# A change to a kernel

A Trainium2 kernel in Tile. Each change is traced through the code before it is run; then its result is given, and at the end why.

## The inputs

From the reference program:

~~~python
D_MODEL = 1024
BATCH = 1
SEQ = 256
DEPTH = 1
HEAD_DIM = 64
ATTN_HEADS = 8
ATTN_WIDTH = ATTN_HEADS * HEAD_DIM
ROPE_DIM = HEAD_DIM // 4
ROPE_THETA = 500000.0
DILATED_PATTERNS = ((128, 1), (512, 4), (2048, 16))
HG_HEADS = 4
HG_EXPAND = 128
HG_VDIM = 128
HG_KDIM = HG_HEADS * HG_EXPAND
HG_WIDTH = HG_HEADS * HG_VDIM
HG_CHUNK = 64
MIX_WIDTH = ATTN_WIDTH + HG_WIDTH
IN_SIZES = (ATTN_WIDTH, ATTN_WIDTH, ATTN_WIDTH, HG_KDIM, HG_KDIM, HG_WIDTH, HG_WIDTH)
IN_COLS = sum(IN_SIZES)
D_FF = 2816
EPS = 1e-6
NEG_INF = -1e30
DEPTH_2 = 2
CHUNK = 64
D_A = D_MODEL // 2
S5_H = 16
S5_G = D_A // S5_H
S5_P = 64
DT_MIN = 1e-3
DT_MAX = 1e-1
D_B = D_MODEL - D_A
POOL_WINDOWS = (2, 4, 8, 16)
POOL_GROUPS = len(POOL_WINDOWS)
POOL_C = D_B // POOL_GROUPS
SB_HEADS = 16
SB_HEAD_DIM = D_MODEL // SB_HEADS
SB_BLOCK = 128
N_EXPERTS = 16
N_EXPERT_GROUPS = 4
EXPERTS_PER_GROUP = N_EXPERTS // N_EXPERT_GROUPS
TOP_K = 2
D_EXPERT = 512
PLE_DIM = 256
LN_EPS = 1e-5
F32 = jnp.float32
def setup_inputs(seed=0):
    out = dict(first_inputs(seed))
    for name, value in second_inputs(seed + 1).items():
        if name != "x":
            out[name + "_2"] = value
    return out
def setup_inputs(seed=0):
    import zlib
    import numpy as np
    out = dict(_drawn_inputs(seed))
    spreads = {}
    factors = {'q_norm': 3.985,
     'k_norm': 4.227,
     's5_lambda_re_2': 64.0,
     's5_b_re_2': 3.438,
     'ffn2_norm': 3.438,
     's5_b_im_2': 6.584,
     's5_c_re_2': 2.778,
     's5_c_im_2': 3.234,
     'ln_ffn_g_2': 2.814,
     'ln_ffn_b_2': 2.954}
    for name, (base, spread) in spreads.items():
        noise = np.random.default_rng([zlib.crc32(name.encode()), seed]).standard_normal(out[name].shape)
        drawn = base * np.exp(spread * noise) if base else spread * noise
        out[name] = jnp.asarray(drawn.astype(out[name].dtype))
    for name, factor in factors.items():
        out[name] = (out[name] * factor).astype(out[name].dtype)
    return out
~~~

## The kernel

This version passes the check below. Parts that the changes do not touch are left out, as marked.

~~~python
from contextlib import ExitStack
import concourse.bass as bass
import concourse.tile as tile
from concourse import mybir
from concourse._compat import with_exitstack
F32 = mybir.dt.float32
F32R = mybir.dt.float32r
BF = mybir.dt.bfloat16
I32 = mybir.dt.int32
AF = mybir.ActivationFunctionType
OP = mybir.AluOpType
AX = mybir.AxisListType
P = 128
D = 1024
T = 256
DFF = 2816
NE = 16
DE = 512
CAP = 64
ALPHA = 4.0 ** 0.25
NEG = -1e30
C_ROPE, C_POOL, C_IOTA = 0, 32, 96
O_UNEG, O_LT, O_HG, O_LOW, O_CNT = 0, 128, 256, 384, 400
NCST, NONCE = 160, 784
V_HGO, V_PSC, V_LB0, V_LB1, V_D, V_LRE, V_LIM, V_LDT = 0, 1, 5, 9, 13, 17, 33, 49
V_G = 65
NVEC = 153
G_FFN1, G_MIX, G_FFN2 = 8, 9, 10
RING, RING3, H3 = 11, 13, 6
SPLIT = 832
PLE = (0, 0, 0, 2, 5, 8)
S5 = ("U0 U0 O0 O0 O1 O1 V0 V0 W0 W1 U1 U1 O2 O2 O3 O3 V1 V1 W2 W3 Y0 Y0 Y2 Y1 Y1 p0 p2 p3 P4 p1 Y2 Y3 "
      "Y3 G0 G1 G2 P5 P6 P7 G3 L0 L1 L2 L3 P0 P1")
MIX = ("q0 q0 q0 q0 q0 q1 q1 q1 q1 q1 A0 A1 A0 v0 A0 A1 v0 v0 v0 h0 A1 A0 h0 A0 h0 A1 A1 h0 f0 f0 A2 f0 "
       "f0 A2 d0 i0 A3 A2 A3 i0 A2 A2 A3 A3 A3 i0 i0 r0 g0 r0 r0 r0 g0 r0 g0 r0 g0 r0 P0 g0 P1 g0 P2 P3 "
       "P4 P5")
STICK = ("V0 V0 V0 V0 Q0 Q0 Q0 Q0 A0 Q1 Q1 A0 A1 Q1 A0 Q1 A1 A0 A1 A2 Q2 Q2 A1 A2 Q2 A3 A3 A2 Q2 A3 A2 A3 "
         "A4 V1 A5 V1 A4 V1 A4 V1 A5 A4 Q3 Q3 A5 Q3 Q3 A6 A5 P0 A7 P1 A6 P2 A6 P3 A7 A6 P4 A7 A7 P5")
@with_exitstack
def transformer_kernel(ctx: ExitStack, tc: tile.TileContext, A, out, stop=None):
    nc = tc.nc
    PE, V, S, G = nc.tensor, nc.vector, nc.scalar, nc.gpsimd
    cpool = ctx.enter_context(tc.tile_pool(name="cst", bufs=1))
    hpool = ctx.enter_context(tc.tile_pool(name="h", bufs=8))
    rpool = ctx.enter_context(tc.tile_pool(name="r", bufs=RING))
    xpool = ctx.enter_context(tc.tile_pool(name="x", bufs=4))
    qpool = ctx.enter_context(tc.tile_pool(name="q", bufs=9))
    mpool = ctx.enter_context(tc.tile_pool(name="m", bufs=1))
    spool = ctx.enter_context(tc.tile_pool(name="s", bufs=7))
    psum = ctx.enter_context(tc.tile_pool(name="ps", bufs=4, space=bass.MemoryType.PSUM))
    pacc = ctx.enter_context(tc.tile_pool(name="pa", bufs=4, space=bass.MemoryType.PSUM))
    def tl(pool, tag, cols, shape, dt, name, bufs=None):
# ... lines 53 to 56 left out
        t = pool.tile([P, cols], dt, tag=tag, name=name, bufs=bufs)
# ... lines 58 to 66 left out
    def H(shape, dt=F32, name="h"):
        return tl(hpool, "h", 1024, shape, dt, name)
    def M(shape, dt=F32, name="m", wide=None):
        if wide is None and cur["both"]:
            cur["m_n"] = (cur.get("m_n", -1) + 1) % (H3 + RING3)
            wide = cur["m_n"] >= H3
        if wide:
            return tl(mpool, "r3", 1024, shape, dt, name, RING3)
        return tl(mpool, "m", 1024, shape, dt, name, H3)
    cur["both"] = True
    def X(shape, dt=F32, name="x"):
        return tl(xpool, "x", 1024, shape, dt, name)
    def XH(shape, dt=F32, name="xh"):
        return tl(xpool, "xh", 1024, shape, dt, name)
    def Q(shape, dt=F32, name="q"):
        return tl(qpool, "q", 512, shape, dt, name)
    def SM(shape, dt=F32, name="s"):
        return tl(spool, "s", 64, shape, dt, name)
    def PT(shape, name="pt"):
        return tl(psum, "t", 512, shape, F32, name)
    def PA(shape, name="pa"):
        return tl(pacc, "a", 512, shape, F32, name)
    LEAD_FIRST = [G,V,V,G]
    LEAD_MIX, LEAD_FFN, LEAD_S5, LEAD_STICK = [G, V, V, V], [G, V, V, V], [G, G, G, G], [G,G]
    LEND = [X, XH] * 4 + [H] * 4
    def fb(ap):
        return ap.bitcast(F32)
    first = XH([P], name="first")
    vec = cpool.tile([P, NVEC], F32, name="vec")
    cst = cpool.tile([P, NCST], F32, name="cst")
# ... lines 97 to 110 left out
    cm05 = cpool.tile([P, 4], F32, name="cm05")
    G.memset(cm05, -0.5)
    qkn = cpool.tile([P, 144], F32, name="qkn")
    hgm = cpool.tile([P, P], mybir.dt.uint8, name="hgm")
    low = cpool.tile([P, 16], mybir.dt.uint8, name="low")
    identr = cpool.tile([P, P], F32R, name="identr")
    ident = fb(identr)
    G.tensor_copy(identr, first)
    mone = cpool.tile([P, 1], F32R, name="mone")
    uneg = cpool.tile([P, P], F32R, name="uneg")
    oneb = cpool.tile([P, 1], BF, name="oneb")
    ltb = cpool.tile([P, P], BF, name="ltb")
    rw = cpool.tile([P, 8, NE], F32, name="rw")
    def late_constants():
        once = M([O_CNT], name="once")
        for i in (G.dma_start(once, A["once"][:, :O_CNT]), G.dma_start(cst, A["cst"]), G.dma_start(qkn, A["qkn"].to_broadcast([P, 144])),
                  G.dma_start(rw, A["router_w"])):
            after(i, cur["g"])
        G.tensor_copy(hgm, once[:, O_HG:O_HG + P])
        G.tensor_copy(low, once[:, O_LOW:O_LOW + 16])
        G.tensor_copy(uneg, once[:, O_UNEG:O_UNEG + P])
        G.memset(once[:, :1], -1.0)
        G.tensor_copy(mone, once[:, :1])
        G.memset(oneb, 1.0)
        G.tensor_copy(ltb, once[:, O_LT:O_LT + P])
    specs = []
    def rows(ap, r0, nr, c0, ncol):
        return ap[r0:r0 + nr * P, c0:c0 + ncol].rearrange("(k p) f -> p k f", p=P)
    def ffn_specs(n):
        w1, w3, w2 = A[n + "_w1"], A[n + "_w3"], A[n + "_w2"]
        for g in range(12):
            if g < 11:
                for w in (w1, w3):
                    for k in range(2):
                        specs.append(rows(w, k * 512, 4, g * 256, 256))
            if g > 0:
                for k in range(2):
                    specs.append(rows(w2, (g - 1) * 256 + k * P, 1, 0, 1024))
    def nat_specs(w, c0):
        for k in range(4):
            specs.append(rows(w, k * 256, 2, c0, 512))
    def tr_specs(w, c0):
        for k in range(2):
            specs.append(rows(w, k * 512, 4, c0, 256))
    def out_specs(w, nk=8):
        for k in range(nk):
            specs.append(rows(w, k * P, 1, 0, 1024))
# ... lines 158 to 178 left out
        def up(w, p):
            for k in range(4):
                for e in (2 * p, 2 * p + 1):
                    specs.append(rows(A[w][i, e], k * 256, 2, 0, 512))
# ... lines 183 to 208 left out
        def __init__(self):
            self.n, self.pos, self.tiles, self.loads = 0, 0, [], []
            self.ring, self.third, self.lent = 0, None, {}
        def slot(self, shape, name):
            if self.n in self.lent:
                return self.lent[self.n](shape, F32, name)
            self.ring += 1
            if self.third is not None and (self.ring - self.third - 1) % (RING + RING3) < RING3:
                return tl(mpool, "r3", 1024, shape, F32, name, RING3)
            return tl(rpool, "r", 1024, shape, F32, name)
        def depth(self):
            return RING + sum(n >= self.pos for n in self.lent) + (0 if self.third is None else RING3)
        def ahead(self, n):
            while self.n < min(len(specs), self.pos + n):
                ap = specs[self.n]
                t = self.slot([ap.shape[1], ap.shape[2]], f"w{self.n}")
                self.loads.append(nc.sync.dma_start(t, ap))
                self.tiles.append(t)
                self.n += 1
        def widen(self):
            self.third = self.ring
            cur["both"] = False
        def lend(self, slots, skip=0):
            self.lent.update((self.n + skip + i, slot) for i, slot in enumerate(slots))
            self.ahead(self.depth() - 1)
        def next(self):
            self.pos += 1
            self.ahead(1 if self.n < self.pos else 0)
            t = self.tiles[self.pos - 1]
            self.ahead(self.depth() - 1)
            return t
    W = Stream()
# ... lines 241 to 243 left out
        hi, lo = XH(sh, F32R, "whi"), X(sh, F32R, "wlo")
# ... lines 245 to 263 left out
    def after(i, j):
        tc.add_manual_dep(i.ins, j.ins.name, mybir.DependencyInfo(
            mybir.DependencyClass.NoSync, mybir.DependencyReason.DATA), reason="order")
    def tables(name):
        i = S.preload_act_table_set(name)
        if "act" in cur:
            after(i, cur["act"])
    def split_to(hi, lo, src, scale=1.0):
        cur["act"] = S.activation(hi, src, AF.Copy if isinstance(scale, float) else AF.Identity, scale=scale)
        if isinstance(scale, float) and scale == 1.0:
            return V.tensor_tensor(lo, src, fb(hi), op=OP.subtract)
        return V.scalar_tensor_tensor(lo, src, scale, fb(hi), op0=OP.mult, op1=OP.subtract)
    def mm3(o, lh, ll, rh, rl, start, stop):
        PE.matmul(o, lh, rh, start=start, stop=False)
        PE.matmul(o, lh, rl, start=False, stop=False)
        PE.matmul(o, ll, rh, start=False, stop=stop)
    def mm(o, l, r, start=True, stop=True, **kw):
        PE.matmul(o, l, r, start=start, stop=stop, **kw)
    def rpow(o, i, eps):
        n = i.shape[-1]
        t = SM([n], name="rp")
        V.tensor_scalar(t, i, eps, None, op0=OP.add)
        cur["pow"] = G.tensor_tensor(o, t, cm05[:, :n], op=OP.pow)
    def rpow_wide(o, i, eps):
        x, t = SM([i.shape[-1]], name="rx"), SM([i.shape[-1]], name="rt")
        V.tensor_scalar(x, i, eps, None, op0=OP.add)
        S.activation(o, x, AF.Ln)
        S.activation(o, o, AF.Exp, scale=-0.5)
        V.tensor_tensor(t, o, o, op=OP.mult)
        V.scalar_tensor_tensor(t, t, -0.5, x, op0=OP.mult, op1=OP.mult)
        V.scalar_tensor_tensor(o, t, 1.5, o, op0=OP.add, op1=OP.mult)
    def transposed(src, name="xT"):
        hi = [H([4, T], F32R, name + "h") for _ in range(2)]
        lo = [H([4, T], F32R, name + "l") for _ in range(2)]
        for i in range(2):
            for kk in range(2):
                p = PT([4, P], name=name + "p")
                s = src[i][kk] if isinstance(src[i], list) else src[i][:, kk * 512:(kk + 1) * 512]
                for k in range(4):
                    PE.transpose(p[:, k, :], s[:, k * P:(k + 1) * P], ident)
                tk = slice(i * P, (i + 1) * P)
                cur["lo"] = split_to(hi[kk][:, :, tk], lo[kk][:, :, tk], p)
        return ([hi[k // 4][:, k % 4, :] for k in range(8)], [lo[k // 4][:, k % 4, :] for k in range(8)])
    def gains(row, n, behind=None):
        cur["gains"] = [H([D], name="gain") for _ in range(n)]
        for r in range(n):
            i = (nc.sync if behind else G).dma_start(cur["gains"][r], A["ln"][row + r:row + r + 1, :].to_broadcast([P, D]))
            if behind:
                after(i, behind)
    def rms_T(x, before=None):
# ... lines 314 to 341 left out
        def second(*groups):
            ws = [(g, hh, hl, k) + wsplit() for g, hh, hl in groups for k in range(2)]
            for i in range(2):
                c = slice(i * P, (i + 1) * P)
                order = [(w, j) for w in ws for j in range(2)]
                for (g, hh, hl, k, wh, wl), j in order:
                        d = slice(j * 512, (j + 1) * 512)
                        mm3(acc[i][j], hh[:, k, c], hl[:, k, c], wh[:, 0, d], wl[:, 0, d],
                            g == 0 and k == 0, g == 10 and k == 1)
# ... lines 351 to 374 left out
        def finish(i):
            for j in range(2):
                c = slice(j * 512, (j + 1) * 512)
                V.scalar_tensor_tensor(x[i][:, c], acc[i][j], 0.5, x[i][:, c], op0=OP.mult, op1=OP.add)
        return finish
    def natural_units(xh, xl):
        ps = [PA([512], name="nat") for _ in range(2)]
        for kk in range(4):
            wh, wl = wsplit()
            for k2 in range(2):
                k = kk * 2 + k2
                for i in range(2):
                    c = slice(i * P, (i + 1) * P)
                    mm3(ps[i], xh[k][:, c], xl[k][:, c], wh[:, k2, :], wl[:, k2, :], k == 0, k == 7)
            if kk < 3:
                yield
        return ps
    def transp_units(xh, xl):
        ws = [wsplit() for _ in range(2)]
        p = PA([2, T], name="tr")
        for sub in range(2):
            c = slice(sub * P, (sub + 1) * P)
            for k in range(8):
                wh, wl = ws[k // 4]
                mm3(p[:, sub, :], wh[:, k % 4, c], wl[:, k % 4, c], xh[k], xl[k], k == 0, k == 7)
            if sub == 0:
                yield
        return p
    def run(program, parts):
        gens = {}
        for n in program.split():
            if n not in gens:
                gens[n] = parts[n[0]](int(n[1]))
            next(gens[n], None)
        for n, g in gens.items():
            for _ in g:
                assert False, n
    def whole(units):
        try:
            while True:
                next(units)
        except StopIteration as e:
            return e.value
    def natural(xh, xl):
        return whole(natural_units(xh, xl))
    def transp(xh, xl):
        return whole(transp_units(xh, xl))
    class Project:
        def __init__(self, n=8):
            self.acc = [[PA([512], name="oacc") for _ in range(2)] for _ in range(2)]
            self.k, self.n = 0, n
        def add(self, *chunks):
            ws = [wsplit() for _ in chunks]
            for i in range(2):
                order = [(n, j) for n in range(len(chunks)) for j in range(2)]
                for n, j in order:
                        mh, ml = chunks[n]
                        c = slice(j * 512, (j + 1) * 512)
                        k = self.k + n
                        mm3(self.acc[i][j], mh[:, i * P:(i + 1) * P], ml[:, i * P:(i + 1) * P],
                            ws[n][0][:, 0, c], ws[n][1][:, 0, c], k == 0, k == self.n - 1)
            self.k += len(chunks)
        def finish(self, x, scale):
            def f(i):
                for j in range(2):
                    c = slice(j * 512, (j + 1) * 512)
                    V.scalar_tensor_tensor(x[i][:, c], x[i][:, c], scale, self.acc[i][j], op0=OP.mult, op1=OP.add)
                return x[i][:, :512], x[i][:, 512:]
            return f
    def project_out(chunks, x, scale, last=3):
        pr = Project(len(chunks))
        for c in chunks[:-last]:
            pr.add(c)
        pr.add(*chunks[-last:])
        return pr.finish(x, scale)
    def mixer(x, before):
# ... lines 451 to 455 left out
        ml = [M([4, T], F32R, "mxl") for _ in range(2)]
        chunks = [(mh[k // 4][:, k % 4, :], ml[k // 4][:, k % 4, :]) for k in range(8)]
        qT = M([4, T], name="qT")
        kB = [M([2, 2, T], name="kB") for _ in range(2)]
# ... lines 460 to 462 left out
        def qk(c):
# ... lines 464 to 488 left out
            for i in range(2):
                p = PT([4, P], name="qkT")
                for h in range(4):
                    PE.transpose(p[:, h, :], outs[i][:, h * P:(h + 1) * P], ident)
                tk = slice(i * P, (i + 1) * P)
                if c == 0:
                    S.activation(qT[:, :, tk], p, AF.Copy, scale=0.125)
                else:
                    for g in range(2):
                        S.copy(kB[g][0:64, :, 0, tk], p[0:64, 2 * g:2 * g + 2, :])
                        V.tensor_copy(kB[g][64:128, :, 1, tk], p[64:128, 2 * g:2 * g + 2, :])
        masks = M([1024], name="masks")
        reset, negm, count = masks[:, :T], masks[:, T:T + 384], masks[:, T + 384:T + 768]
# ... lines 502 to 505 left out
        av = M([2, 512], name="av")
        hi = M([2, 512], name="hi")
        def values(d):
            def f(c):
                ps = yield from natural_units(xh, xl)
                for i in range(2):
                    S.copy(d[:, i, :], ps[i])
            return f
        def attention(pr):
            es, pts = [], []
            for i in range(2):
# ... lines 517 to 522 left out
                V.tensor_tensor(e, s, negm[:, c0:c0 + nk][:, None, :].to_broadcast([P, 2, nk]),
                                op=OP.add)
                V.tensor_reduce(mx[:, 0:2], e, axis=AX.X, op=OP.max, negate=True)
                for h in range(2):
                    S.activation(e[:, h, :], e[:, h, :], AF.Exp, bias=mx[:, h:h + 1])
# ... lines 528 to 535 left out
            for i in range(2):
# ... lines 537 to 539 left out
                for h in range(2):
                    for b in range(i + 1):
                        PE.transpose(pt[:, h, b * P:(b + 1) * P], e[:, h, b * P:(b + 1) * P], ident)
                q = Q([2, nk], name="pTs")
                S.copy(q, pt)
# ... lines 545 to 547 left out
            for i in range(2):
                for b in range(i + 1):
                    for h in range(2):
                        v = av[:, b, (2 * pr + h) * 64:(2 * pr + h + 1) * 64]
                        mm(po[h * 64:(h + 1) * 64, i * P:(i + 1) * P], v, pts[i][:, h, b * P:(b + 1) * P],
                           start=b == 0, stop=b == i)
            split_to(chunks[pr][0], chunks[pr][1], po)
        hq, a, b, c, d = (M([4, T], name=n) for n in ("hq", "ha", "hb", "hc", "hd"))
        lb = SM([3, 4], name="lb")
# ... lines 557 to 561 left out
        def queries(_):
            for g in range(2):
                p = yield from transp_units(xh, xl)
                S.copy(hq[:, 2 * g:2 * g + 2, :], p)
                if g == 0:
                    yield
        def gates(_):
            for g in range(2):
                p = yield from transp_units(xh, xl)
                cur["act"] = S.activation(a[:, 2 * g:2 * g + 2, :], p, AF.Sigmoid)
                if g == 0:
                    yield
# ... lines 574 to 597 left out
        def recurrence(_):
            klN = [Q([4, P], name="klN") for _ in range(2)]
            at = [Q([4, P], name="at") for _ in range(2)]
            for i in range(2):
                pk = PT([4, P], name="pk")
                pa = PT([4, P], name="pat")
                tk = slice(i * P, (i + 1) * P)
                for h in range(4):
                    PE.transpose(pk[:, h, :], c[:, h, tk], ident)
                S.copy(klN[i], pk)
                for h in range(4):
                    mm(pa[:, h, :], d[:, h, tk], b[:, h, tk])
                V.memset(at[i], 0.0)
                V.copy_predicated(at[i], hgm[:, None, :].to_broadcast([P, 4, P]), pa)
                yield
            st = {}
            for n in range(3):
# ... lines 615 to 617 left out
                for h in range(4):
                    mm(pu[:, h, :], klN[i][rr, h, :], hi[rr, i, h * P:(h + 1) * P])
                st[n + 1] = Q([4, P], name="st")
                if n == 0:
# ... lines 622 to 627 left out
            for i in range(2):
                pr = PT([4, P], name="rec")
                for h in range(4):
                    mm(pr[:, h, :], at[i][:, h, :], hi[:, i, h * P:(h + 1) * P], start=True, stop=False,
                       skip_group_check=True)
                    for r in range(2):
                        n = 2 * i + r
                        if n:
                            mm(pr[r * 64:(r + 1) * 64, h, :], b[:, h, n * 64:(n + 1) * 64], st[n][:, h, :],
                               start=False, stop=True, skip_group_check=True)
                sq = Q([4, P], name="rsq")
                S.activation(sq, pr, AF.Square, scale=128.0 ** -0.5)
# ... lines 640 to 646 left out
        def outputs(_):
# ... lines 648 to 651 left out
            for i in range(2):
# ... lines 653 to 655 left out
                for h in range(4):
                    PE.transpose(po[:, h, :], o[:, h, :], ident)
                tk = slice(i * P, (i + 1) * P)
                split_to(mh[1][:, :, tk], ml[1][:, :, tk], po, vec[:, V_HGO:V_HGO + 1])
                yield
        pj = []
        def project(k):
            if not pj:
                pj.append(Project())
            pj[0].add(*(chunks[j] for j in ((k,) if k < 5 else (5, 6, 7))))
            yield
        run(MIX, {"q": qk, "v": values(av), "i": values(hi), "h": queries, "f": gates, "d": decays, "A": attention,
                  "r": recurrence, "g": outputs, "P": project})
        return pj[0].finish(x, 1.0)
    def cmul(orr, oi, ar, ai, br, bi, tmp, eng=None):
        e = eng or V
        e.tensor_tensor(tmp[0], ar, br, op=OP.mult)
        e.tensor_tensor(tmp[1], ai, bi, op=OP.mult)
        e.tensor_tensor(orr, tmp[0], tmp[1], op=OP.subtract)
        e.tensor_tensor(tmp[0], ar, bi, op=OP.mult)
        e.tensor_tensor(tmp[1], ai, br, op=OP.mult)
        e.tensor_tensor(oi, tmp[0], tmp[1], op=OP.add)
    def s5_prep(pr):
        z = M([28, 16], name="s5z", wide=True)
        lre, lim = vec[:, V_LRE:V_LRE + 16], vec[:, V_LIM:V_LIM + 16]
        dt, mag, ang, sn, cs, half = (z[:, n, :] for n in range(6))
# ... lines 682 to 687 left out
        def bcast(q):
            return q[:, :, None].to_broadcast([P, 16, 32])
        def params():
            pr["bc"] = [M([2, 16, 32], name="bc", wide=False) for _ in range(2)]
            for n in range(2):
                G.dma_start(pr["bc"][n].rearrange("p a t h -> p (a t h)"), A["bc"][:, n * 1024:(n + 1) * 1024])
# ... lines 694 to 722 left out
        def powers():
            cmul(*pw[1], lbr, lbi, lbr, lbi, t)
            cmul(*pw[2], *pw[1], lbr, lbi, t)
            cmul(*pw[3], *pw[1], *pw[1], t)
            V.tensor_tensor(r4, mag, mag, op=OP.mult)
            V.tensor_tensor(r4, r4, r4, op=OP.mult)
            cmul(*un[0], cs, sn, cs, sn, t)
            cmul(*un[1], *un[0], *un[0], t)
        def inputs():
            pr["ws"] = [M([2, 4, 4, 32], name="ws", wide=True) for _ in range(4)]
            b = pr["bc"][0]
            for n in range(4):
# ... lines 735 to 745 left out
        def kernels(o):
            def f():
                if o == 0:
                    pr["cim"] = Q([16, 32], name="cim")
                    V.tensor_scalar(pr["cim"], pr["bc"][1][:, 1], -1.0, None, op0=OP.mult)
                    pr["bx"] = [M([2, 4, P], name="bx", wide=True) for _ in range(4)]
                    pr["kt"] = [M([16, 2, 32], name="kt", wide=False) for _ in range(2)]
                    G.memset(pr["kt"][0], 0.0)
                    G.memset(pr["kt"][1], 0.0)
                wp = pr["ws"][o].rearrange("p r t j h -> p r t (j h)")
                for ri in range(2):
                    p = PT([4, P], name="bxp")
                    for i in range(4):
                        PE.transpose(p[:, i, :], wp[:, ri, i, :], ident)
                    S.copy(pr["bx"][o][:, ri], p)
                pk = PT([4, 32], name="k")
                for i in range(4):
                    tt = 4 * o + i
                    mm(pk[:, i, :], wp[:, 0, i, :], pr["bc"][1][:, 0, tt, :], start=True, stop=False)
                    mm(pk[:, i, :], wp[:, 1, i, :], pr["cim"][:, tt, :], start=False, stop=True)
                for j in range(4):
                    for jj in range(j + 1):
# ... lines 768 to 771 left out
        def outputs():
            pr["cy"] = [M([2, 16, 32], name="cy", wide=n < 2) for n in range(4)]
            c = pr["bc"][1]
            for n in range(4):
                tmp = M([2, 16, 32], name="ctmp", wide=True)
                tmp = [tmp[:, 0], tmp[:, 1]]
                cy = pr["cy"][n]
                cmul(cy[:, 0], cy[:, 1], c[:, 0], c[:, 1], bcast(pw[n][0]), bcast(pw[n][1]), tmp, G)
                V.tensor_scalar(cy[:, 1], cy[:, 1], -1.0, None, op0=OP.mult)
        def tables():
            E = pr["E"] = [M([16, 64], name="er", wide=True), M([16, 64], name="ei", wide=True)]
            tmp = M([2, 16, 32], name="etmp", wide=True)
            tmp = [tmp[:, 0], tmp[:, 1]]
            G.memset(E[0][:, :, 0:1], 1.0)
            G.memset(E[1][:, :, 0:1], 0.0)
            u = un[1]
            for k in range(6):
# ... lines 789 to 792 left out
                if k < 5:
                    w = un[k % 2]
                    cmul(*w, *u, *u, t)
                    u = w
            R4 = pr["R4"] = M([16, 64], name="r4", wide=True)
            V.tensor_copy(R4, r4[:, :, None].to_broadcast([P, 16, 64]))
            V.memset(R4[:, :, 0:1], 0.0)
        return {0: [params], 1: [powers], 2: [inputs], 4: [kernels(0)], 5: [kernels(1)], 6: [kernels(2)],
                7: [kernels(3)], 8: [outputs], 9: [tables]}
    def s5_pool(x, pr, before):
# ... lines 803 to 805 left out
        cur["lead"] = LEAD_S5[:]
        us, uT, vT, uq = M([2, 2, T], name="uT", wide=True), [], [], M([16, 64], name="uq", wide=False)
        E, R4 = pr["E"], pr["R4"]
        sp = [M([16, 64], name="sr", wide=False), M([16, 64], name="si", wide=True)]
        for q in sp:
            G.memset(q[:, :, 0:1], 0.0)
        def octet(o):
# ... lines 813 to 815 left out
            for i in range(4):
                for j in range(4):
                    mm(pu[j * 32:(j + 1) * 32, i, :], ident[:, i * 32:(i + 1) * 32], u4[:, j, :])
            S.copy(uq[:, oc, :], pu)
            yield
# ... lines 821 to 873 left out
        def inputs(c):
            p = yield from transp_units(xh, xl)
            S.copy(us[:, c], p)
            uT.append(us[:, c])
        def pool_inputs(c):
            p = yield from transp_units(xh, xl)
            vT.append(Q([2, T], name="vT"))
            S.copy(vT[c], p)
# ... lines 882 to 884 left out
        def pool(g):
            p = PT([T], name="pool")
            mm(p, pw[:, g, :], pooled[g])
            split_to(mh[1][:, g, :], ml[1][:, g, :], p, vec[:, V_PSC + g:V_PSC + g + 1])
            yield
        def gelu(o):
            y = yg[o // 2][:, o % 2, :]
            S.activation(y, y, AF.Gelu_apprx_tanh)
            split_to(yh[:, o, :], yl[:, o, :], y)
            yield
# ... lines 895 to 899 left out
            for k in range(4):
                wh, wl = gw[k // 2]
                cc = slice(c * P, (c + 1) * P)
                mm3(p, wh[:, k % 2, cc], wl[:, k % 2, cc], yh[:, k, :], yl[:, k, :], k == 0, k == 3)
            g = Q([T], name="gate")
            S.activation(g, p, AF.Sigmoid)
            V.tensor_tensor(g, g, yg[c // 2][:, c % 2, :], op=OP.mult)
            split_to(mh[0][:, c, :], ml[0][:, c, :], g)
            yield
        po = []
        def project(n):
            if not po:
                po.append(Project())
            po[0].add(*((mh[k // 4][:, (k % 4), :], ml[k // 4][:, (k % 4), :]) for k in ((n,) if n != 1 else (1, 2, 3))))
            yield
        run(S5, {"U": inputs, "V": pool_inputs, "O": octet, "W": windows, "Y": output, "p": pool, "G": gelu, "L": glu,
                 "P": project})
        return po[0].finish(x, ALPHA)
    def ln_stats(halves, eps):
        st = SM([2, 6], name="bst")
        mv = SM([2], name="bmv")
        r = SM([2], name="brs")
        for j in range(2):
            cur["bn"] = V.bn_stats(st[:, j, :], halves[j])
        V.bn_aggr(mv, st.rearrange("p a b -> p (a b)"))
        rpow(r[:, 0:1], mv[:, 1:2], eps)
        cur["hold"] = V.scalar_tensor_tensor(r[:, 1:2], mv[:, 0:1], -1.0, r[:, 0:1], op0=OP.mult, op1=OP.mult)
        return r[:, 0:1], r[:, 1:2], mv[:, 0:1]
    def column(row, k):
        return vec[:, V_G + 8 * row + k:V_G + 8 * row + k + 1]
    def layer_norm_T(x, before, row, eps, then=None):
        qs, hi, lo = [[], []], [], []
        def allocate():
            hi.extend(H([4, T], F32R, "xTh") for _ in range(2))
            lo.extend(H([4, T], F32R, "xTl") for _ in range(2))
        def split(i):
            tk = slice(i * P, (i + 1) * P)
            for kk in range(2):
                split_to(hi[kk][:, :, tk], lo[kk][:, :, tk], qs[i][kk])
        def chunks():
            return ([hi[k // 4][:, k % 4, :] for k in range(8)], [lo[k // 4][:, k % 4, :] for k in range(8)])
        def later():
            allocate()
            split(0)
            split(1)
            return chunks()
        if not then:
            allocate()
        for i in range(2):
            halves = before(i)
            r, m, _ = ln_stats(halves, eps)
            cur["z"] = S.activation(x[i][:, :512], halves[0], AF.Identity, scale=r, bias=m)
            cur["zv"] = V.tensor_scalar(x[i][:, 512:], halves[1], r, m, op0=OP.mult, op1=OP.add)
        for i in range(2):
            if then:
                then(-1 - i, qs)
            for kk in range(2):
                p = PT([4, P], name="xTp")
                for k in range(4):
                    cur["xTp"] = PE.transpose(p[:, k, :], x[i][:, (4 * kk + k) * P:(4 * kk + k + 1) * P], ident)
                q = Q([4, P], name="xTq")
                qs[i].append(q)
                for k in range(4):
                    g, b = column(row, 4 * kk + k), column(row + 1, 4 * kk + k)
                    if kk and not (then and i == 0):
                        a = V.tensor_scalar(q[:, k, :], p[:, k, :], g, b, op0=OP.mult, op1=OP.add)
                        if not then:
                            cur["hold"] = a
                    else:
                        cur["q"] = S.activation(q[:, k, :], p[:, k, :], AF.Identity, scale=g, bias=b)
            if then:
                then(i, qs)
            else:
                split(i)
        if then:
            then(2, qs)
            return later
        return chunks()
    def layer_norm_out(before, eps):
        g, b = cur["gains"]
        o = [H([D], name="o") for _ in range(2)]
        halves = [before(i) for i in range(2)]
        stats = [ln_stats(halves[i], eps) for i in range(2)]
        for i in range(2):
            r, m, mean = stats[i]
            c = slice(SPLIT, D)
            S.activation(o[i][:, c], halves[i][1][:, SPLIT - 512:], AF.Identity, scale=r, bias=m)
            G.tensor_tensor(o[i][:, c], o[i][:, c], g[:, c], op=OP.mult)
            G.tensor_tensor(o[i][:, c], o[i][:, c], b[:, c], op=OP.add)
            for c, h in ((slice(0, 512), halves[i][0]), (slice(512, SPLIT), halves[i][1][:, :SPLIT - 512])):
                after(V.scalar_tensor_tensor(o[i][:, c], h, mean, g[:, c], op0=OP.subtract, op1=OP.mult), cur["bn"])
# ... lines 991 to 994 left out
    def onehot(rk, q):
        oh = Q([2, 4 * CAP], F32R, "oh")
        iota = cst[:, C_IOTA:C_IOTA + CAP][:, None, :].to_broadcast([P, 4, CAP])
        for t in range(2):
            V.tensor_tensor(oh[:, t, :].rearrange("p (e s) -> p e s", s=CAP), iota,
                            rk[:, t, 4 * q:4 * q + 4, None].to_broadcast([P, 4, CAP]), op=OP.is_equal)
        return oh
    def router(p, parts):
# ... lines 1003 to 1012 left out
        def better(v, n):
            ge, gt = Q([n, 4, 4], name="ge"), Q([n, 4, 4], name="gt")
            a, b = v[:, :, None, :].to_broadcast([P, n, 4, 4]), v[:, :, :, None].to_broadcast([P, n, 4, 4])
            V.tensor_tensor(ge, a, b, op=OP.is_ge)
            V.tensor_tensor(gt, a, b, op=OP.is_gt)
            V.copy_predicated(ge.rearrange("p n a b -> p n (a b)"), low[:, None, :].to_broadcast([P, n, 16]),
                              gt.rearrange("p n a b -> p n (a b)"))
            c = SM([n, 4], name="better")
            V.tensor_reduce(c.rearrange("p n a -> p (n a)"), ge.rearrange("p n a b -> p (n a) b"), axis=AX.X, op=OP.add)
            return c
# ... lines 1023 to 1026 left out
        V.tensor_scalar(one, one, 0.5, None, op0=OP.is_lt)
        ob = spool.tile([P, 2, NE], BF, tag="ob", name="ob", bufs=2)
# ... lines 1029 to 1032 left out
        mm(pk[:, 0, :], ltb, ob[:, 0, :])
        mm(pk[:, 1, :], oneb.to_broadcast([P, P]), ob[:, 0, :], stop=False)
        mm(pk[:, 1, :], ltb, ob[:, 1, :], start=False)
        mm(pk[:, 2, :], oneb.to_broadcast([P, P]), ob[:, 0, :], stop=False)
        cur["rank"] = PE.matmul(pk[:, 2, :], oneb.to_broadcast([P, P]), ob[:, 1, :], start=False, stop=True)
        parts.pop(0)("score", "rank")
        rk = SM([2, NE], name="rank")
# ... lines 1040 to 1045 left out
        ci = spool.tile([P, 1], I32, tag="ci", name="ci", bufs=2)
        V.tensor_copy(ci, cn)
        V.tensor_tensor(sc, sc, ob, op=OP.mult)
        ws = SM([2], name="wsum")
        V.tensor_reduce(ws, sc, axis=AX.X, op=OP.add)
# ... lines 1051 to 1053 left out
        V.tensor_scalar(late, rk, float(CAP), None, op0=OP.is_ge)
        V.scalar_tensor_tensor(late, late, 1.0 / ALPHA, sc, op0=OP.mult, op1=OP.mult)
        return oh, rk, sc, late, ci
    def slots_T(oh, sc, p):
        t_ = PT([T + NE], name="ohTp")
        for t in range(2):
            PE.transpose(t_[:, t * P:(t + 1) * P], fb(oh[p // 2])[:, t, p % 2 * P:(p % 2 + 1) * P], ident)
        for t in range(2):
            mm(t_[:, T:], fb(oh[p // 2])[:, t, p % 2 * P:(p % 2 + 1) * P], sc[:, t, :],
               start=t == 0, stop=t == 1)
        o, g = Q([T], F32R, "ohT"), SM([1], name="sgate")
        S.copy(o, t_[:, :T])
        for h in range(2):
            r, e = slice(h * 64, (h + 1) * 64), T + 2 * p + h
            V.tensor_scalar(g[r, :], t_[r, e:e + 1], 1.0 / ALPHA, None, op0=OP.mult)
        return o, g
    def ple_projection(i, pro):
# ... lines 1071 to 1073 left out
        def part(t, j):
            def f(act, pe=None):
                c = slice(j * 512, (j + 1) * 512)
                p = PA([512], name="pro")
                for k in range(2):
                    a = PE.matmul(p, pt[:, k, t * P:(t + 1) * P], pj[k][:, 0, c], start=k == 0, stop=k == 1)
                    if pe:
                        after(a, cur[pe])
                a = S.activation(pro[t][:, c], p, AF.Copy, scale=1.0 / ALPHA)
                after(a, cur[act])
            return f
        return [part(t, j) for t in range(2) for j in range(2)]
    def moe_layer(i, x, before, row, eps, next_gains):
# ... lines 1087 to 1111 left out
        def then(t, qs):
# ... lines 1113 to 1118 left out
            elif t == 1:
                for u in range(2):
                    for k in range(8):
                        cur["lg"] = PE.matmul(lg[:, u, :], qs[u][k // 4][:, k % 4, :], rw[:, k, :],
                                              start=k == 0, stop=k == 7)
                        if u == 0 and k == 0:
                            after(cur["lg"], cur["xTp"])
                after(V.tensor_tensor(nl[0], x[0], fb(nh[0]), op=OP.subtract), cur["zv"])
                after(S.copy(nh[1], x[1]), cur["q"])
                G.tensor_tensor(nl[1], x[1], fb(nh[1]), op=OP.subtract)
            elif t == 2:
                routed.extend(router(lg, parts))
# ... lines 1131 to 1133 left out
                W.lend([X,XH]*2, 18)
        xT = layer_norm_T(x, before, row, eps, then)
        oh, rk, sc, late, ci = routed
        def up(p, h, chunks=range(4)):
            for kk in chunks:
                ws = [W.next() for _ in range(2)]
                for k2 in range(2):
                    k = 2 * kk + k2
                    for e in range(2):
                        c = (p % 2) * P + e * 64
                        mm(h[e * 64:(e + 1) * 64, :], xg[p // 2, k][:, c:c + 64], ws[e][:, k2, :],
                           start=k == 0, stop=k == 7)
        def hidden(h1, h3):
            s = Q([512], name="es")
            S.activation(s, h1, AF.Silu)
            V.tensor_tensor(s, s, h3, op=OP.mult)
            return s
        def hidden_T(s):
            ht = PT([4, P], name="ehT")
            for f in range(4):
                PE.transpose(ht[:, f, :], s[:, f * P:(f + 1) * P], ident)
            hT = Q([4, P], name="ehTs")
            S.copy(hT, ht)
            return hT
        def down(p, hT, sg):
            ys = [PT([512], name="ey") for _ in range(2)]
            for f in range(4):
                ws = [W.next() for _ in range(2)]
                for j in range(2):
                    for e in range(2):
                        mm(ys[j][e * 64:(e + 1) * 64, :], hT[:, f, e * 64:(e + 1) * 64],
                           ws[e][:, 0, j * 512:(j + 1) * 512], start=f == 0, stop=f == 3)
            y = [(Q([512], F32R, "yh"), Q([512], F32R, "yl")) for _ in range(2)]
            for j in range(2):
                split_to(*y[j], ys[j], sg)
            return y
        def combine(p, y, o):
            skip = dict(skip_group_check=True) if p >= last else {}
            for t in range(2):
                o_ = o[:, t * P:(t + 1) * P]
                cs = [PT([512], name="early") for _ in range(2)] if p < last else comb[t]
                for j in range(2):
                    mm(cs[j], o_, y[j][0], start=p <= last, stop=False, **skip)
                for j in range(2):
                    mm(cs[j], o_, y[j][1], start=False, stop=p < last or p == 7, **skip)
                    if p < last:
                        d = slice(j * 512, (j + 1) * 512)
                        if p == 0:
                            V.tensor_copy(x[t][:, d], cs[j])
                        else:
                            V.tensor_tensor(x[t][:, d], x[t][:, d], cs[j], op=OP.add)
        last = len(PLE) - 3
        acc = [[PA([512], name="gacc") for _ in range(2)] for _ in range(2)]
        def gate(k):
            wh, wl = wsplit(G)
            for t in range(2):
                for j in range(2):
                    c = slice(j * 512, (j + 1) * 512)
                    tk = slice(t * P, (t + 1) * P)
                    mm3(acc[t][j], xTh[k][:, tk], xTl[k][:, tk], wh[:, 0, c], wl[:, 0, c], k == 0, k == 7)
        h1, h3 = PT([512], name="h1"), PT([512], name="h3")
        up(0, h1)
        up(0, h3)
        s = hidden(h1, h3)
        for p in range(8):
            if p == 4:
                v = nc.values_load(ci[0:1, 0:1], min_val=0, max_val=T)
                with tc.If(v > CAP):
                    overflow(i, x, nh, nl, late, row)
            if p < 7:
                h1 = PT([512], name="h1")
                up(p + 1, h1, (0, 1))
            hT = hidden_T(s)
            if p < 7:
                up(p + 1, h1, (2, 3))
            o, sg = slots_T(oh, sc, p)
            if p == 7:
                gains(*next_gains, W.loads[W.pos + 7])
            y = down(p, hT, sg)
            if p == 0:
                xTh, xTl = xT()
            if p <= last:
                for k in range(*PLE[p + 1:p + 3]):
                    gate(k)
            if p == last:
                for t in range(2):
                    for j in range(2):
                        c = slice(j * 512, (j + 1) * 512)
                        g = Q([512], name="pg")
                        S.activation(g, acc[t][j], AF.Sigmoid)
                        V.tensor_tensor(g, g, pro[t][:, c], op=OP.mult)
                        V.tensor_tensor(x[t][:, c], x[t][:, c], g, op=OP.add)
                comb = [[PA([512], name="comb") for _ in range(2)] for _ in range(2)]
            if p < 7:
                h3 = PT([512], name="h3")
                up(p + 1, h3)
                s = hidden(h1, h3)
                if p % 2 == 0 and p < 6:
                    oh.append(onehot(rk, p // 2 + 1))
                    gather(p // 2 + 1, oh)
            if p == 0:
                x[:] = [H([D], name="acc") for _ in range(2)]
            combine(p, y, o)
            if p == last:
                for t in range(2):
                    tk = slice(t * P, (t + 1) * P)
                    for k in range(8):
                        for t_ in (xTh, xTl):
                            mm(comb[t][k // 4][:, k % 4 * P:(k % 4 + 1) * P], t_[k][:, tk], identr,
                               start=False, stop=False, skip_group_check=True)
            if p == 6:
                for t in range(2):
                    xs = XH([D], F32R, "acch"), X([D], F32R, "accl")
                    split_to(*xs, x[t])
                    for part in xs:
                        for j in range(2):
                            mm(comb[t][j], identr, part[:, j * 512:(j + 1) * 512], start=False, stop=False,
                               skip_group_check=True)
        return lambda t: comb[t]
    def overflow(i, x, nh, nl, late, row):
        xf = [XH([D], name="of") for _ in range(2)]
        for t in range(2):
            V.tensor_tensor(xf[t], fb(nh[t]), fb(nl[t]), op=OP.add)
        xT = [XH([4, T], name="ofT") for _ in range(2)]
        for k in range(8):
            p = PT([2, P], name="ofp")
            for t in range(2):
                PE.transpose(p[:, t, :], xf[t][:, k * P:(k + 1) * P], ident)
            S.activation(xT[k // 4][:, k % 4, :], p.rearrange("p a b -> p (a b)"), AF.Identity,
                         scale=column(row, k), bias=column(row + 1, k))
        for e in range(NE):
            hT = X([4, T], name="ofh")
            for f2 in range(2):
                hs = []
                for w in ("moe_w1", "moe_w3"):
                    p = PT([2, T], name="ofh")
                    ws = [X([4, T], name="ofw") for _ in range(2)]
                    for k in range(2):
                        nc.sync.dma_start(ws[k], rows(A[w][i, e], k * 512, 4, f2 * 256, 256))
                    for s in range(2):
                        for k in range(8):
                            mm(p[:, s, :], ws[k // 4][:, k % 4, s * P:(s + 1) * P], xT[k // 4][:, k % 4, :],
                               start=k == 0, stop=k == 7)
                    hs.append(p)
                h = hT[:, 2 * f2:2 * f2 + 2, :]
                S.activation(h, hs[0], AF.Silu)
                V.tensor_tensor(h, h, hs[1], op=OP.mult)
            w2 = [x_([D], name="of2") for x_ in (X, X, XH, XH)]
            for f in range(4):
                nc.sync.dma_start(w2[f], A["moe_w2"][i, e, f * P:(f + 1) * P, :])
            for t in range(2):
                ys = [PT([512], name="ofy") for _ in range(2)]
                for f in range(4):
                    for j in range(2):
                        mm(ys[j], hT[:, f, t * P:(t + 1) * P], w2[f][:, j * 512:(j + 1) * 512],
# ... lines 1289 to 1293 left out
    def stick(x, before, row, eps):
# ... lines 1295 to 1305 left out
        def values(c):
            ps = yield from natural_units(xh, xl)
            for t in range(2):
                S.copy(av[t][:, c * 512:(c + 1) * 512], ps[t])
        def queries(c):
            p = yield from transp_units(xh, xl)
            S.activation(qT[c // 2][:, 2 * (c % 2):2 * (c % 2) + 2, :], p, AF.Copy, scale=0.125)
            yield
            p = yield from transp_units(xh, xl)
            S.copy(kT[c // 2][:, 2 * (c % 2):2 * (c % 2) + 2, :], p)
        pr_ = []
        def project(k):
            if not pr_:
                pr_.append(Project(8))
            ks = (k,) if k < 5 else (5, 6, 7)
            pr_[0].add(*((oh[j // 4][:, j % 4, :], ol[j // 4][:, j % 4, :]) for j in ks))
            yield
        def pair(pr):
            kk = kT[pr // 4][:, pr % 4, :]
            qq = qT[pr // 4][:, pr % 4, :]
            bank = [PT([4, P], name="z") for _ in range(2)]
            z = [t[:, 0:3, :] for t in bank]
            po = [t[:, 3, :] for t in bank]
            for b in range(2):
                for h in range(2):
                    r = slice(h * 64, (h + 1) * 64)
                    mm(z[h][:, 2 * b:2, :] if b == 0 else z[h][:, 2, :], kk[r, b * P:(b + 1) * P], qq[r, b * P:],
                       start=b == 0, stop=False, skip_group_check=True)
            w = [Q([3, P], name="w") for _ in range(2)]
            parts = [[Q([3, P], F32R, name="sp") for _ in range(2)] for _ in range(2)]
            def causal(t):
                G.affine_select(t[:, 0:3:2, :], t[:, 0:3:2, :], pattern=[[0, 2], [1, P]], base=0,
                                channel_multiplier=-1, compare_op=OP.is_gt, fill=0.0)
# ... lines 1339 to 1346 left out
            for h in range(2):
                for n, t in enumerate(parts[h]):
                    mm(z[h], uneg, t, start=False, stop=False, skip_group_check=True)
                    mm(z[h][:, 1, :], mone.to_broadcast([P, P]), t[:, 2, :], start=False, stop=n == 1, skip_group_check=True)
                S.activation(w[h], z[h], AF.Exp)
                causal(w[h])
                yield
            for n, (b, c) in enumerate(((0, 0), (0, 1), (1, 2))):
                for h in range(2):
                    v = slice((2 * pr + h) * 64, (2 * pr + h + 1) * 64)
                    mm(po[min(n, 1)][h * 64:(h + 1) * 64, :], av[b][:, v], w[h][:, c, :], start=False,
                       stop=n != 1, skip_group_check=True)
            if pr % 4 == 0:
                oh[pr // 4], ol[pr // 4] = H([4, T], F32R, "soh"), H([4, T], F32R, "sol")
            for i in range(2):
                tk = slice(i * P, (i + 1) * P)
                split_to(oh[pr // 4][:, pr % 4, tk], ol[pr // 4][:, pr % 4, tk], po[i])
        run(STICK, {"V": values, "Q": queries, "A": pair, "P": project})
        return pr_[0].finish(x, ALPHA)
    def dump(x):
        for i in range(2):
            nc.sync.dma_start(out[i * P:(i + 1) * P, :], x[i])
    W.ahead(RING)
    def both(f):
        f(0)
        f(1)
        dump(xt)
# ... lines 1374 to 1390 left out
def _constants():
# ... lines 1392 to 1394 left out
    tq = np.arange(T)[:, None]
    tk = np.arange(T)[None, :]
    d = tq - tk
    cnt = ((d >= 0) & (d <= 128)).astype(np.float32)
    for win, dil in ((512, 4), (2048, 16)):
# ... lines 1400 to 1431 left out
    def put(c, m):
        v[:, c:c + m.shape[0]] = m.T
# ... lines 1434 to 1460 left out
def kernel(**inputs):
# ... lines 1462 to 1464 left out
    from concourse.bass_utils import run_bass_kernel_spmd as _run
    nc = _bacc.Bacc("TRN2", target_bir_lowering=False, num_devices=1)
    arrays, aps = {}, {}
    for name, a in _arrays({k: _np.asarray(v) for k, v in inputs.items()}).items():
        arrays[f"in_{name}"] = a
        aps[name] = nc.dram_tensor(f"in_{name}", a.shape, mybir.dt.from_np(a.dtype), kind="ExternalInput").ap()
    o = nc.dram_tensor("out_0", (T, D), F32, kind="ExternalOutput").ap()
# ... lines 1472 to 1476 left out
~~~

## The check

Each version is built for the chip and then run in the instruction-level simulator with its race detector on. The run must end, and the outputs must be finite and agree with the reference within bounds. A version can fail by a data race, a semaphore race, a deadlock, NaN or inf, wrong values, a read of memory that it has not written, or a refusal by the build. The simulator fills memory that was never written with NaN and refuses most reads of bytes that still belong to an earlier tile. Tile gives a tile its slot at its first write; tiles of one tag take their slots in the order in which the code first writes them, while other ready work may be reordered; a deadlock over slots is found when the kernel is built.

## Change 1, to the kernel above

~~~diff
--- before.py
+++ after.py
@@ -942,7 +942,7 @@
             allocate()
             split(0)
             split(1)
-            return chunks()
+            return chunks(), (hi, lo)
         if not then:
             allocate()
         for i in range(2):
@@ -1211,7 +1211,7 @@
                 gains(*next_gains, W.loads[W.pos + 7])
             y = down(p, hT, sg)
             if p == 0:
-                xTh, xTl = xT()
+                (xTh, xTl), (whole_h, whole_l) = xT()
             if p <= last:
                 for k in range(*PLE[p + 1:p + 3]):
                     gate(k)
@@ -1235,12 +1235,17 @@
                 x[:] = [H([D], name="acc") for _ in range(2)]
             combine(p, y, o)
             if p == last:
+                yT = [Q([2, T], name="yT") for _ in range(4)]
+                for n in range(4):
+                    c = slice(n % 2 * 2, n % 2 * 2 + 2)
+                    V.tensor_tensor(yT[n], fb(whole_h[n // 2])[:, c], fb(whole_l[n // 2])[:, c], op=OP.add)
                 for t in range(2):
-                    tk = slice(t * P, (t + 1) * P)
-                    for k in range(8):
-                        for t_ in (xTh, xTl):
-                            mm(comb[t][k // 4][:, k % 4 * P:(k % 4 + 1) * P], t_[k][:, tk], identr,
-                               start=False, stop=False, skip_group_check=True)
+                    for kk in range(2):
+                        pn = PT([4, P], name="yn")
+                        for k in range(4):
+                            PE.transpose(pn[:, k, :], yT[2 * kk + k // 2][:, k % 2, t * P:(t + 1) * P], ident)
+                        d = slice(kk * 512, (kk + 1) * 512)
+                        V.tensor_tensor(x[t][:, d], x[t][:, d], pn.rearrange("p a b -> p (a b)"), op=OP.add)
             if p == 6:
                 for t in range(2):
                     xs = XH([D], F32R, "acch"), X([D], F32R, "accl")
~~~

### Trace

1. The diff, in order.
 - Hunk 1: `later()` in `layer_norm_T` returns `chunks(), (hi, lo)`. It touches the return shape and the four H-tag tiles.
 - Hunk 2: at `p == 0` the result is unpacked as `(xTh, xTl), (whole_h, whole_l)`.
 - Hunk 3: at `p == last` four Q tiles `yT` (tag "q", 9 slots) are written by VectorE from hi plus lo. The 32 matmuls of `xTh`/`xTl` against `identr` into `comb` (tag "a") go. In their place come four PT banks `pn` (tag "t", 4 slots), 16 PE transposes, and four VectorE adds into `x[t]`.

2. Return shape. Does any other caller receive the new pair? `layer_norm_T` returns `later` only `if then:`; otherwise it returns `chunks()` directly. `moe_layer` passes `then`, and its only printed call is `xT()` at `p == 0`. `chunks()` is itself a pair of lists and `(hi, lo)` a pair of lists, so the nested unpacking matches. `allocate()` has extended `hi` and `lo` to two tiles each by then. `whole_h` does not collide with the function `whole`.

3. When does the block run? `PLE` has 6 entries, so `last = 3`. `whole_h` was bound at p=0. Its tiles are written by `split(0)` and `split(1)`, covering tokens 0..127 and 128..255 of both kk tiles, so all of [4, 256] is written before the read at p=3.

4. Indices of `yT`. n=0: `c = slice(0, 2)`, tile 0, chunks 0,1. n=1: `slice(2, 4)`, tile 0, chunks 2,3. n=2: tile 1, chunks 4,5. n=3: tile 1, chunks 6,7. Each source is [P, 2, 256], matching `Q([2, T])` of 512 columns. The bitcast through `fb` keeps 4-byte elements, and both inputs and the output are SBUF tiles of 128 partitions from partition 0, so the quadrant condition of the Trainium skill's VectorE page is not touched.

5. Indices of the transposes. For kk, k the source is `yT[2*kk + k//2][:, k % 2, ...]`. kk=0,k=0: yT[0] half 0, chunk 0. kk=0,k=3: yT[1] half 1, chunk 3. kk=1,k=2: yT[3] half 0, chunk 6. kk=1,k=3: chunk 7. This is chunk 4*kk+k in each case, landing in columns kk*512 + k*128 of `x[t]`. The removed form put chunk k in `comb[t][k // 4]` at `k % 4 * P`, the same place. Token slice t*128 becomes the partition dimension. `pn` is 4*128*4 = 2048 bytes, one bank, and the flattened view is [P, 512].

6. Are values preserved? `lo` is written as `src - fb(hi)`, so hi+lo gives back the fp32 value up to rounding. The question is whether `x[t]` still reaches the result after p=3. At p=0 `combine` does `V.tensor_copy(x[t][:, d], cs[j])`; p=1,2 add; p=3 adds the gate term, then the new term. At p=6 `split_to(*xs, x[t])` splits `x[t]`, and both parts are multiplied by `identr` into `comb[t][j]`. The residual therefore arrives once with weight 1, as before. `x` was replaced by the "acc" tiles at p=0, so the adds hit the accumulators and not the normalized input.

7. Does `comb` lose its group opening? `combine(3)` issues `mm(cs[j], o_, y[j][0], start=p <= last, ...)` with start true for each of the four banks; that stays. Later writes use start=False until p=7, where stop is set on the lo product. The removed matmuls had neither start nor stop. By the Trainium skill's PSUM page, `first_mm` clears the bits and overwrites, so the p=3 product still initializes all 512 columns of each bank on 128 partitions (token slice of 128). The middle trips accumulate there properly.

8. Q slots: can the four `yT` starve? At p=3 the printed Q tiles in write order are `hT`, `o`, four `y`, four `pg`, `s` for p=4, then `yT`. `oh[2]` lives across; `oh[0]` and `oh[1]` have their last reads in `slots_T(1)` and `slots_T(3)`. `o` and `y` free once `combine(3)` has read them, earlier in code. Its banks `comb` need only the old `acc` banks, read by the Sigmoid. Live with `yT`: oh[2], s(4), four yT = 6 of 9.

9. Could an unseen Q holder matter, such as `xg` from `gather`? Before the change p=3 already held oh[2], o, four y and up to three pg for 9 slots. A group of four more persistent Q tiles, feeding p=4 and p=5, would leave 10 claims while `y` fills, and `combine(3)` could not finish before they were freed. Such holders are thus incompatible with the passing base. The `gather` lines are left out; nothing printed adds a holder.

10. PT slots: `h1`, `h3` of p=4 are consumed by `hidden`, and `ys` by `split_to`, all before. Each `pn` needs a free slot and its `yT` tiles, and is released by its VectorE add, which needs `x[t]` after the gate add. Four `pn` fit four slots, and h1(5) comes behind them in order. No `pn` depends on a later PT tile, so no cycle forms.

11. H slots: `whole_h`/`whole_l` formerly ended at the p=3 matmuls; their last reader is now the `yT` add at the same place. The "gain" tiles at p=7 come later. The lifetime does not stretch.

12. Legality. `PE.transpose` takes fp32 SBUF data and `ident`, as for other fp32 tiles, and writes PSUM. The VectorE add has one PSUM input and one SBUF input, which the skill permits, and writes SBUF. In-place `x[t]` uses the identical slice. GpSimd is absent.

13. Ordering and names. Tile tracks yT write to transpose, transpose to add, and add to the later split. At p=4 `overflow` sits in `tc.If` and gets `x`, `nh`, `nl`, `late`; some of its lines are left out, but additions to `x` are tracked likewise. The new loop reuses `c`, `k`, `t`, `n`, `d`, not `i` or `p`, so `overflow(i, ...)` and the outer loop keep their values. No `after` edge names a removed matmul.

14. Weighing: indices, scale, lifetimes and bank opening all agree. The riskiest new access is the set of four `yT` Q slots beside `oh[2]` and `s`; it closes because `combine(p, y, o)` precedes them and frees five slots. The remaining doubt is in unseen Q users. The forecast is that the version ends cleanly with matching values.

Verdict before the run: it passes the check (chance of passing: 90 in 100).

### Result

The version passed the check. It also gave the right result on a Trainium2 chip.

## Why change 1 passed

A near version deadlocked:

~~~text
DeadlockException: Deadlock detected!
Tile yT_7716 (needed by I-7718, InstTensorTensor from kernel.py::1240) is waiting for a slot of tag 'h' of pool 'h' (bufs=8); all of that tag's slots are held by acc_7069, acc_7070, xTh_6982, xTh_6983, xTl_6984, xTl_6985, xg_7444, xg_7445.
Tile w332_9736 (needed by I-9737, InstDMACopy from kernel.py::225) is waiting for a slot of tag 'r' of pool 'r' (bufs=11); all of that tag's slots are held by w308_7530, w309_7532, w323_7673, w324_7675, w325_7681, w326_7683, w327_7689, w328_7691, w329_7697, w330_7699, w331_9734.
[cut]
~~~

From that version to this one:

~~~diff
--- before.py
+++ after.py
@@ -1236,12 +1236,13 @@
             combine(p, y, o)
             if p == last:
-                yT = [H([4, T], name="yT") for _ in range(2)]
-                for kk in range(2):
-                    V.tensor_tensor(yT[kk], fb(whole_h[kk]), fb(whole_l[kk]), op=OP.add)
+                yT = [Q([2, T], name="yT") for _ in range(4)]
+                for n in range(4):
+                    c = slice(n % 2 * 2, n % 2 * 2 + 2)
+                    V.tensor_tensor(yT[n], fb(whole_h[n // 2])[:, c], fb(whole_l[n // 2])[:, c], op=OP.add)
                 for t in range(2):
                     for kk in range(2):
                         pn = PT([4, P], name="yn")
                         for k in range(4):
-                            PE.transpose(pn[:, k, :], yT[kk][:, k, t * P:(t + 1) * P], ident)
+                            PE.transpose(pn[:, k, :], yT[2 * kk + k // 2][:, k % 2, t * P:(t + 1) * P], ident)
                         d = slice(kk * 512, (kk + 1) * 512)
                         V.tensor_tensor(x[t][:, d], x[t][:, d], pn.rearrange("p a b -> p (a b)"), op=OP.add)
~~~

The place that could most easily break is the slot for `yT` while `whole_h` and `whole_l` are still alive. Their last readers are the new adds that write `yT`.

The near version wrote `yT = [H([4, T], name="yT") for _ in range(2)]`. Its message lists all 8 slots of tag 'h': two `acc`, two `xTh`, two `xTl`, two `xg`. The four `xTh`/`xTl` slots wait for the two adds that read them, and the first add waits for a slot. The two `acc` tiles are `x`, which the later adds and the split at `p == 6` still read. The `xg` pair likely serves `up` for experts p=4 and p=5; `gather` is left out. The ring tile in the message is likely the consequence of this stall.

This version writes `yT = [Q([2, T], name="yT") for _ in range(4)]`, so the adds claim no 'h' slot. In tag 'q' (9 slots), `combine(p, y, o)` stands before them and releases `o` and the four `y`. `oh[2]`, `s` and four `yT` make 6. The half indices keep chunk 4*kk+k in its place.

The deciding rule, from the task's text and the message: a tile takes its slot at its first write, and an instruction cannot wait for a slot that only it, or later code that itself waits for it, frees.

The trace in hindsight. The forecast was right. Step 8 decided it: the Q count at p=3, with `combine(p, y, o)` freeing five slots before `yT`. Step 11 adds that the lifetime of `whole_h`/`whole_l` does not stretch, though it never counts tag 'h' as full at that point. Steps 8 and 9 rested on left-out lines for other Q holders, among them `gather`, and step 9 argued from what the passing kernel can hold. The near message puts `xg_7444` and `xg_7445` in tag 'h', and the clean build settles the doubt about unseen Q users. The run and the chip result settle the values that steps 5 to 7 predicted.

To carry over. When a change adds a temporary computed from long-lived tiles, count the live holders of the tag it is drawn from at its first write, and include the sources that only this computation can release.
